# A change to a kernel

A Trainium2 kernel in raw Bass. Each change is traced through the code before it is run; then its result is given, and at the end why.

## The inputs

From the reference program:

~~~python
D_MODEL = 1024
BATCH = 1
SEQ = 256
DEPTH = 2
N_MEM = 256
RMS_EPS = 1e-6
MAX_POS_OFFSET = 1024
MASK_VALUE = -1e30
SSM_GROUPS = 32
SSM_GROUP_CH = 16
SSM_WIDTH = SSM_GROUPS * SSM_GROUP_CH
SSM_STATE = 64
MLA_HEADS = 8
MLA_Q_RANK = 512
MLA_KV_RANK = 256
MLA_NOPE = 64
MLA_ROPE = 32
MLA_V = 64
MLA_WIDTH = MLA_HEADS * MLA_V
ROPE_THETA = 10000.0
Q_BLOCK = 128
HG_HEADS = 4
HG_DK = 128
HG_DV = 128
HG_WIDTH = HG_HEADS * HG_DK
HG_CHUNK = 64
X_HEADS = 4
X_HEAD_DIM = 128
X_WIDTH = X_HEADS * X_HEAD_DIM
D_FF = -(-(8 * D_MODEL) // (3 * 256)) * 256
N_BRANCH = 3
IN_SPLITS = [SSM_WIDTH, MLA_Q_RANK, MLA_KV_RANK, MLA_ROPE,
             HG_HEADS * HG_DK, HG_HEADS * HG_DK, HG_HEADS * HG_DV, HG_HEADS * HG_DV,
             N_BRANCH * D_MODEL]
D_IN = sum(IN_SPLITS)
HEAD_DIM = 64
SWA_Q_HEADS = 8
SWA_KV_HEADS = 2
WINDOW = 128
BLOCK = 128
DIFF_HEADS = 4
DIFF_QK_DIM = 64
DIFF_V_DIM = 2 * DIFF_QK_DIM
D_FF_2 = ((8 * D_MODEL // 3 + 127) // 128) * 128
EPS = 1e-6
def setup_inputs(seed=0):
    out = dict(first_inputs(seed))
    for name, value in second_inputs(seed + 1).items():
        if name != "x":
            out[name + "_2"] = value
    return out
def setup_inputs(seed=0):
    import zlib
    import numpy as np
    out = dict(_drawn_inputs(seed))
    spreads = {}
    factors = {'ssm_lam_re': 8.0,
     'ssm_lam_im': 2.754,
     'ssm_b_re': 3.882,
     'ssm_b_im': 3.739,
     'ssm_c_re': 3.892,
     'ssm_c_im': 3.839,
     'ssm_log_step': 2.934,
     'mla_q_norm': 6.066,
     'norm_cross': 5.526,
     'norm_mem': 2.714,
     'qn_a_2': 8.0,
     'kn_a_2': 8.0,
     'sink_2': 8.0,
     'qn_b_2': 5.236,
     'kn_b_2': 5.571,
     'lk2_2': 3.676,
     'subln_2': 3.592,
     'g_ffn_2': 3.082,
     'conv_b_2': 4.446}
    for name, (base, spread) in spreads.items():
        noise = np.random.default_rng([zlib.crc32(name.encode()), seed]).standard_normal(out[name].shape)
        drawn = base * np.exp(spread * noise) if base else spread * noise
        out[name] = __import__('jax').numpy.asarray(drawn.astype(out[name].dtype))
    for name, factor in factors.items():
        out[name] = (out[name] * factor).astype(out[name].dtype)
    return out
~~~

## The kernel

This version passes the check below. Parts that the changes do not touch are left out, as marked.

~~~python
import itertools
from contextlib import ExitStack
import numpy as np
import concourse.bass as bass
from concourse import mybir
ALU = mybir.AluOpType
ACT = mybir.ActivationFunctionType
F32 = mybir.dt.float32
F32R = mybir.dt.float32r
I32 = mybir.dt.int32
U8 = mybir.dt.uint8
AX_X = mybir.AxisListType.X
P = 128
S = 256
TT = S // P
DM = 1024
KT = DM // P
DEPTH = 2
EPS = 1e-6
# ... lines 20 to 22 left out
PAIRS = 16
# ... lines 24 to 30 left out
FT = DFF // P
# ... lines 32 to 34 left out
SWQ, SWKV, DFH = 8, 2, 4
HD = 64
QK_UNITS = [[(0, 8, 0)], [(512, 2, 1), (768, 4, 2)], [(1024, 4, 2), (1280, 4, 3)], [(1536, 4, 3)]]
NU = len(QK_UNITS)
RSLOTS = 4
# ... lines 40 to 43 left out
def build(nc, T, out):
    with ExitStack() as ctx:
        def sb(name, shape, dt=F32):
            return ctx.enter_context(nc.sbuf_tensor(name, shape, dt))
        ht_at, _ = nc.bump_sbuf(KT * S * 4)
        ot_at, _ = nc.bump_sbuf(8 * S * 4)
        htl_at, _ = nc.bump_sbuf(KT * S * 4)
        pb_at, _ = nc.bump_sbuf(2048 * 4)
        m_at, _ = nc.bump_sbuf(5760 * 4)
        X = sb("X", [P, TT, DM])
        XN = sb("XN", [P, TT, DM])
        HTH = nc.alloc_sbuf_tensor_at("HTH", [P, KT, S], F32R, offset=ht_at)
        HTF = nc.alloc_sbuf_tensor_at("HTF", [P, KT, S], F32, offset=ht_at)
        HTL = nc.alloc_sbuf_tensor_at("HTL", [P, KT, S], F32R, offset=htl_at)
# ... lines 58 to 60 left out
        M = nc.alloc_sbuf_tensor_at("M", [P, 5760], F32, offset=m_at)
# ... lines 62 to 88 left out
        PAR = sb("PAR", [P, 432])
# ... lines 90 to 92 left out
        HSSQ = sb("HSSQ", [P, 2, 32])
        HRSTD = sb("HRSTD", [P, 2, 32])
        NHALF = sb("NHALF", [P, 64])
# ... lines 96 to 101 left out
        CT = sb("CT", [P, 2, PAIRS, 32])
# ... lines 103 to 108 left out
        SMALL = sb("SMALL", [P, 64])
# ... lines 110 to 120 left out
        sem = Sems()
# ... lines 122 to 163 left out
        ybt = M[:, 512:1536].rearrange("p (t n) -> p t n", t=TT)
# ... lines 165 to 176 left out
        NR2 = 4 * FT
        C2 = NR1
        C3 = C2 + DEPTH * NR2
# ... lines 180 to 207 left out
        split_before = {}
# ... lines 209 to 218 left out
        def wait_full(eng, name, split_to=None):
# ... lines 220 to 249 left out
        def _(pe):
# ... lines 251 to 271 left out
            def freed(*name):
                wait_freed(pe, name)
            def chunk(name, srcs, k, cols, low="dve"):
                n = len(chunks)
                chunks.append((name, srcs, k, cols))
                if low is None:
                    pe.wait_ge(sem[f"w_full{n % RSLOTS}"], raw_full(n))
# ... lines 279 to 385 left out
            def token_row(n):
                pe.wait_ge(sem["rstd"], n + 1)
# ... lines 388 to 492 left out
            def ssm_c(l):
                for c in range(2):
                    ps = begin("cT", l, c)
                    for q in range(4):
                        m = pe.transpose(ps[:, q * P:q * P + P], crow[c][:, q, :, :].rearrange("p a b -> p (a b)"),
                                         IDENT[:, :])
                    end(m, "cT", l, c)
            def ssm_in(l, q):
                if q == 0:
                    freed("bT", l, 0)
                    freed("bT", l, 1)
                freed("u", l, q)
                for j in range(4):
                    ps = begin("bu", l, q, j)
                    for c in range(2):
                        m = pe.matmul(ps[:, c * S:c * S + S], BT[32 * j:32 * j + 32, q, c, :],
                                      UT[32 * j:32 * j + 32, q, :], start=(c == 0), stop=(c == 1),
                                      skip_group_check=True)
                    end(m, "bu", l, q, j)
# ... lines 512 to 550 left out
            for l in range(DEPTH):
# ... lines 552 to 581 left out
                def latent_sums():
                    freed("kv", l, 0)
                    for j in range(2):
                        freed("ql", l, j)
# ... lines 586 to 602 left out
                if l:
                    ssm_in(l, 0)
                ssm_u(3)
                if l:
                    ssm_in(l, 1)
                hf, hq = mixer_in("hf", 1824, 4), mixer_in("hq", 1312, 4)
# ... lines 609 to 622 stand in the diff
                for _ in hq:
                    pass
                ssm_out(l, 0)
                ssm_in(l, 2)
                mixer_tokens("hi", 2336)
                mixer_tokens("hg", 2848)
                if l:
                    ssm_out(l, 1)
                    ssm_in(l, 3)
                for _ in kv:
                    pass
                if l == 0:
                    ssm_out(l, 1)
                    ssm_in(l, 3)
                for _ in ql:
# ... lines 638 to 640 left out
                for j in range(2):
                    freed("ql", l, j)
# ... lines 643 to 679 left out
                for b in range(TT):
                    freed("lev", l, 7, b)
                freed("lev", l, 8, 0)
                for tt in range(TT):
                    freed("hi", l, tt)
# ... lines 685 to 827 left out
            for l in range(DEPTH):
# ... lines 829 to 833 left out
                def qk_T(unit, js):
                    pe.wait_ge(sem["roped2"], NU * l + unit + 1)
                    for j in js:
                        ps = begin("qk2", l, j)
                        for k in range(2):
                            for tt in range(TT):
                                m = pe.transpose(ps[:, k * S + tt * P:k * S + tt * P + P], srcs[2 * j + k](tt), IDENT[:, :])
                        end(m, "qk2", l, j)
                def proj(j, kstep=2):
                    return token_steps(("p2", l, j), "w_in_2", l, HT2, KT, 512 * j, 512 if j < 4 else 256, low=None,
                                       kstep=kstep)
                def window_scores(h):
                    r = 64 * (h % 2)
                    ps = begin("a2", "s", (l, h))
# ... lines 848 to 854 left out
                    end(m, "a2", "s", (l, h))
                def window_probs(h):
                    freed("a2", "s", (l, h))
                    probs_T("a2", (l, h))
                def window_out(h):
                    freed("a2", "t", (l, h))
                    for tt in range(TT):
# ... lines 862 to 864 left out
                        for kt in range(TT):
                            m = pe.matmul(ps[:, h * HD:h * HD + HD], t_buf("a2", h)[:, kt, tt * P:tt * P + P],
                                          proj2[:, kt, 640 + (h // 4) * HD:640 + (h // 4) * HD + HD],
# ... lines 868 to 871 left out
                def diff_scores(h):
                    r = 64 * (h % 2)
                    scores("a2", (l, SWQ + h), qkT[r:r + 64, 6 + h // 2, :], qkT[r:r + 64, 10 + h // 2, :])
                def diff_probs(g):
                    i = SWQ + 2 * g + 1
                    pe.wait_ge(sem["probs"], probs_at["a2", l, i])
                    probs_T("a2", (l, i))
                def diff_out(g):
                    i = SWQ + 2 * g + 1
                    pt = t_buf("a2", i)
                    freed("a2", "t", (l, i))
                    ps = begin("do", l, g)
                    for tt in range(TT):
                        for kt in range(TT):
                            m = pe.matmul(ps[:, tt * P:tt * P + P], pt[:, kt, tt * P:tt * P + P],
                                          proj2[:, kt, 1792 + g * P:1792 + g * P + P],
                                          start=(tt == 0 and kt == 0), stop=(tt == 1 and kt == 1),
                                          skip_group_check=True)
                    end(m, "do", l, g)
                def out_T(tag, src, j):
                    ps = begin(tag, l, j)
                    for k in range(2):
                        for tt in range(TT):
                            m = pe.transpose(ps[:, k * S + tt * P:k * S + tt * P + P],
                                             src[:, tt, (2 * j + k) * P:(2 * j + k) * P + P], IDENT[:, :])
                    end(m, tag, l, j)
                for j in range(3):
                    steps = proj(j)
                    if j == 0:
# ... lines 901 to 911 stand in the diff
                rest = itertools.chain(proj(3), proj(4, kstep=4))
                for h in range(SWQ):
                    window_scores(h)
                    next(rest, None)
                    if h == SWQ - 2:
                        qk_T(2, (4, 5))
                    if h == SWQ - 1:
                        for j in (3, 5):
                            freed("qk2", l, j)
# ... lines 921 to 928 left out
                qk_T(3, (6,))
                diff_scores(2)
                for tt in range(TT):
                    freed("p2", l, 4, tt)
                window_out(SWQ - 1)
                diff_scores(3)
                for tt in range(TT):
# ... lines 936 to 960 stand in the diff
                    freed("do", l, i)
                out_T("ybT", ybt, 1)
                next(mix)
                freed("ybT", l, 1)
                for _ in mix:
# ... lines 966 to 971 left out
        def low_parts(eng, who, done, upto):
            for m in range(done[0], min(upto, len(splits))):
                n, low = splits[m]
                if low == who:
                    width = chunks[n][2] * chunks[n][3]
                    eng.wait_ge(sem["high"], high_done(m))
                    s, v = low_done(m)
                    h = WH[:, m % HSLOTS, 0:width].bitcast(F32)
                    eng.tensor_tensor(WL[:, m % HSLOTS, 0:width], W[:, n % RSLOTS, 0:width], h, ALU.subtract)\
# ... lines 981 to 984 left out
        def _(sp):
# ... lines 986 to 1001 left out
            def later_params():
                for l in range(DEPTH):
                    later(R2[l][0:3 * FT, :], T["conv_w_2"][l].rearrange("j (f p) -> (j f) p", p=P))
                    later(R2[l][3 * FT:4 * FT, :], T["conv_b_2"][l].rearrange("(f p) -> f p", p=P))
                later(POSI[:, :], T["positions"][0].rearrange("(t p) -> p t", p=P),
                      allow_slow_non_contiguous=True)
                def spread(dst, name, n):
                    later(dst, T[name].rearrange("(o l) n -> o l n", o=1).broadcast_to([P, DEPTH, n]))
                spread(GNB[:, :, :], "hg_g_norm", P)
                spread(SINK[:, :, :], "sink_2", SWQ)
                for i, name in enumerate(("lq1_2", "lk1_2", "lq2_2", "lk2_2")):
                    spread(LRAW[:, :, i, :], name, HD)
# ... lines 1014 to 1022 left out
                        for half in range(2):
                            sp.dma_start(crow[c][64 * half:64 * half + 64, :, g, :], src[64 * half:64 * half + 64])\
                                .then_inc(sem["ssm_rows"], 16)
            for n, (name, srcs, k, cols) in enumerate(chunks):
# ... lines 1027 to 1035 stand in the diff
                if n >= RSLOTS:
                    s, v = chunk_release[n - RSLOTS]
                    sp.wait_ge(sem[s], v)
                dst = W[:, n % RSLOTS, 0:k * cols].rearrange("p (k n) -> p k n", k=k)
                part = cols // len(srcs)
                for i, src in enumerate(srcs):
                    sp.dma_start(dst[:, :, i * part:(i + 1) * part], src).then_inc(sem[f"w_full{n % RSLOTS}"], 16)
# ... lines 1043 to 1048 left out
        def _(pool):
            count = [0]
            def link(ins):
                count[0] += 1
                ins.then_inc(sem["pool_chain"], 1)
                pool.wait_ge(sem["pool_chain"], count[0])
            def signal(ins, name, value):
                ins.then_inc(sem[name], 1)
                pool.wait_ge(sem[name], value)
# ... lines 1058 to 1064 left out
            link(pool.memset(NHALF[:, :], -0.5))
            link(pool.memset(ONES[:, :], 1.0))
            link(pool.memset(HALFPI[:, :], TWO_PI / 4))
            link(pool.memset(SMALL[:, :], 0.0))
# ... lines 1069 to 1076 left out
            def norm_rstd(n, halves=True):
                if halves:
                    halves_seen[0] += 1
                    pool.wait_ge(sem["ssq_half"], halves_seen[0])
                    link(pool.tensor_scalar(QSQ[:, :, 0], QSQ[:, :, 0], EPS, None, ALU.add))
                pool.wait_ge(sem["ssq"], n + 1)
                if halves:
                    link(pool.tensor_tensor(SSQ[:, n, :], QSQ[:, :, 0], QSQ[:, :, 1], ALU.add))
                else:
                    link(pool.tensor_scalar(SSQ[:, n, :], SSQ[:, n, :], EPS, None, ALU.add))
                last = pool.tensor_tensor(RSTD[:, n, :], SSQ[:, n, :], NHALF[:, 0:TT], ALU.pow)
# ... lines 1088 to 1090 left out
                signal(last, "rstd", n + 1)
            def rope_angles():
                pool.wait_ge(sem["params_later"], 16 * N_LATER)
                link(pool.tensor_copy(POSF[:, :], POSI[:, :]))
                for tab, posv, inv, half in ((RC1, POSF, INVF1, ROPE // 2), (RC2, TOKI, INVF2, HD // 2)):
# ... lines 1096 to 1107 left out
            def both_parts(m):
                n, _ = splits[m]
                width = chunks[n][2] * chunks[n][3]
                pool.wait_ge(sem[f"w_full{n % RSLOTS}"], raw_full(n))
# ... lines 1112 to 1118 left out
            def split_to(upto):
                for m in range(lows[0], min(upto, len(splits))):
                    if splits[m][1] == "both":
                        both_parts(m)
                        lows[0] = m + 1
                    else:
                        low_parts(pool, "pool", lows, m + 1)
# ... lines 1126 to 1137 left out
            for l in range(DEPTH):
                norm_rstd(nrm, halves=l > 0)
                nrm += 1
                if l == 0:
# ... lines 1142 to 1144 left out
                    for j in range(HD // 2):
                        link(pool.memset(INVF2[:, j:j + 1], float(np.float32(THETA ** (-2 * j / HD) / (2 * np.pi)))))
                    rope_angles()
                wait_freed(pool, ("lssq", l))
                link(pool.tensor_scalar(HSSQ[:, 0, 0:4], HSSQ[:, 0, 0:4], EPS, None, ALU.add))
                signal(pool.tensor_tensor(HRSTD[:, 0, 0:4], HSSQ[:, 0, 0:4], NHALF[:, 0:4], ALU.pow), "lat_rstd", l + 1)
                signal(halves_of(mix_half, HTF, 2, 6), "mix_halves", l + 1)
                split_to(split_before["gate", l, 5, 1])
                pool.wait_ge(sem["y_ready"], 4 * (l + 1))
                signal(halves_of(glu_half, UT, 2), "glu_halves", l + 1)
                split_to(split_before["glu", l, 1, 1, 1])
                wait_full(pool, ("lev", l, 8, 0))
                load_mem()
                split_to(split_before["glu", l, 1, 0, 1])
                norm_rstd(nrm, halves=False)
                nrm += 1
                split_to(split_before["cv", l, 1])
# ... lines 1162 to 1165 left out
                split_to(split_before["xo", l, 1, 1])
# ... lines 1167 to 1171 left out
            for i, name in enumerate(("qn_a_2", "kn_a_2", "qn_b_2", "kn_b_2")):
                spread(QKG[:, :, i, :], name, HD)
# ... lines 1174 to 1180 left out
            link(pool.affine_select(out=MASK[:, :, :], in_=MASK[:, :, :], compare_op=ALU.is_ge, fill=NEG,
                                    base=128, pattern=[[P, TT], [-1, S]], channel_multiplier=1))
            signal(pool.affine_select(out=MASK[:, :, :], in_=MASK[:, :, :], compare_op=ALU.is_ge, fill=NEG,
                                    base=128, pattern=[[-P, TT], [1, S]], channel_multiplier=-1), "band", 1)
# ... lines 1185 to 1190 stand in the diff
                    link(pool.tensor_scalar(v, v, 1.0 / P, EPS, ALU.mult, ALU.add))
                    signal(pool.tensor_tensor(v, v, NHALF[:, 0:2], ALU.pow), "yb_rstd", DFH * l + g + 1)
                norm_rstd(nrm)
                nrm += 1
        @block.scalar
        def _(act):
            count = [0]
            def link(ins):
                count[0] += 1
                ins.then_inc(sem["act_chain"], 1)
                act.wait_ge(sem["act_chain"], count[0])
            def signal(ins, name, value):
                ins.then_inc(sem[name], 1)
                act.wait_ge(sem[name], value)
# ... lines 1205 to 1214 left out
            def split_to(upto):
                for m in range(highs[0], min(upto, len(splits))):
                    n, who = splits[m]
                    if who == "both":
                        continue
                    width = chunks[n][2] * chunks[n][3]
                    act.wait_ge(sem[f"w_full{n % RSLOTS}"], raw_full(n))
                    if m >= HSLOTS:
                        s, v = split_release[m - HSLOTS]
                        act.wait_ge(sem[s], v)
                    signal(copy(WH[:, m % HSLOTS, 0:width], W[:, n % RSLOTS, 0:width]), "high", high_done(m))
                highs[0] = max(highs[0], upto)
            def full(*name):
                wait_full(act, name, split_to)
            def norm_sums(n, src, squares=XN):
# ... lines 1230 to 1233 left out
                signal(ins, "ssq", n + 1)
            def sum_of(n, version, *which):
                for i in which:
# ... lines 1237 to 1242 left out
                    if i == 3:
                        signal(ins, "ssq", n + 1)
            def norm_in(n, name, l, version):
                base = split_before[(*version, *bank_order[-1])]
# ... lines 1247 to 1266 left out
            def norm_rows(n, src, dst=XN):
                split_to(ahead(("hT", n, 0)) - 1)
                act.wait_ge(sem["rstd"], n + 1)
# ... lines 1270 to 1284 left out
            def evict(dst, *name, width=512, func=ACT.Copy, scale=1.0, split=True):
                wait_full(act, name, split_to if split else None)
                free_after(act.activation(dst, bank(name)[:, 0:width], func, scale=scale), *name)
# ... lines 1288 to 1290 left out
            def exps(tag, m, i):
                act.wait_ge(sem["row_max"], map_at[tag, *m])
                if tag == "cross":
                    n = 4 * m[0] + 2
                    ps = bank((tag, "s", m))
                    for tt in range(TT):
                        ins = act.activation(p_buf(tag, i)[:, tt, :], ps[:, tt * S:tt * S + S], ACT.Exp,
                                             bias=NMX[:, i % 4, tt:tt + 1], scale=RSTD[:, n, tt:tt + 1],
                                             accum_out=SUM[:, i % 4, tt:tt + 1])
                        if tt < TT - 1:
                            link(ins)
                    free_after(ins, tag, "s", m)
                    return
                if tag == "a2":
                    if i < SWQ:
                        link(act.activation(SINKE[:, i, :], NMX[:, i, :], ACT.Exp, bias=SINK[:, m[0], i:i + 1]))
                    ps = bank((tag, "s", m))
                    for tt in range(TT):
                        ins = act.activation(p_buf(tag, i)[:, tt, :], ps[:, tt * S:tt * S + S], ACT.Exp,
                                             bias=NMX[:, i, tt:tt + 1], accum_out=SUM[:, i, tt:tt + 1])
                        if tt < TT - 1:
                            link(ins)
                    free_after(ins, tag, "s", m)
                    return
                ins = None
                for tt in range(TT):
                    if ins is not None:
                        link(ins)
                    p = p_buf(tag, i)[:, tt, :]
                    ins = act.activation(p, p, ACT.Exp, bias=NMX[:, i % 4, tt:tt + 1], accum_out=SUM[:, i % 4, tt:tt + 1])
                signal(ins, "exps", HEADS * m[0] + i + 1)
# ... lines 1322 to 1379 left out
            def setup_states():
                act.wait_ge(sem["sst"], 1)
                link(act.activation(SST[:, 2, :], SST[:, 2, :], ACT.Exp))
                link(act.activation(SMALL[:, 20:28], SMALL[:, 20:28], ACT.Exp))
# ... lines 1384 to 1394 left out
            for l in range(DEPTH):
# ... lines 1396 to 1402 left out
                else:
                    split_to(split_before["ffd", l - 1, 1, 1])
# ... lines 1405 to 1410 left out
                def take_kv():
# ... lines 1412 to 1417 left out
                    evict(krtok, "kv", l, "kr", width=2 * ROPE)
# ... lines 1419 to 1426 left out
                def take_hi():
                    for tt in range(TT):
                        evict(HV[:, tt, :], "hi", l, tt)
                def take_hg():
                    for tt in range(TT):
                        evict(HG[:, tt, :], "hg", l, tt, func=ACT.Silu)
                if l == 0:
                    evict(RB, "rb", mix_norm, width=S)
                for q in range(2):
                    tables(l, q)
                if l:
                    evict(RB, "rb", mix_norm, width=S)
                    tables(l, 2)
                    take_bu(l, 0)
                    tables(l, 3)
# ... lines 1442 to 1450 stand in the diff
                    evict(two(HQ, j), "hq", l, j, func=ACT.Silu)
                take_bu(l, 2)
                if l == 0:
# ... lines 1454 to 1463 left out
                evict(HSSQ[:, 0, 0:4], "lssq", l, width=4)
                act.wait_ge(sem["lat_rstd"], l + 1)
                for part, width in ((0, 512), (1, 256)):
                    for tt in range(TT):
                        evict(qtok[:, tt, part * 512:part * 512 + width], "uq", l, part, tt, width=width,
                              scale=HRSTD[:, 0, tt:tt + 1])
                for half in range(2):
                    for tt in range(TT):
# ... lines 1472 to 1476 left out
                        link(copy(kt[:, :, 0:NOPE], ps[:, :, 0:NOPE], HRSTD[:, 0, 2 + tt:3 + tt]))
                        free_after(copy(vt, ps[:, :, NOPE:P], HRSTD[:, 0, 2 + tt:3 + tt]), *name)
# ... lines 1479 to 1489 left out
                def gate(n):
                    for tt in range(TT):
                        evict(gates[:, tt, n * 512:n * 512 + 512], "gate", l, n, tt, func=ACT.Sigmoid)
# ... lines 1493 to 1508 left out
                def glu_gate(h):
                    for tt in range(TT):
                        if 4 * l + 2 * h + tt >= 2:
                            act.wait_ge(sem["glu_used"], 4 * l + 2 * h + tt - 1)
                        evict(PB[:, 1024 + 512 * tt:1536 + 512 * tt], "glu", l, h, 1, tt, func=ACT.Sigmoid)
# ... lines 1514 to 1579 left out
            split_to(split_before["ffd", DEPTH - 1, 1, 1])
            final_gain = lambda k: PAR[:, CFIN + k:CFIN + k + 1]
# ... lines 1582 to 1591 left out
            for l in range(DEPTH):
                if l:
                    own_gain = lambda k: gain("g_attn_2", l, k, KT)
                    split_to(split_before["f2d", l - 1, 1, 1])
# ... lines 1596 to 1599 left out
                else:
# ... lines 1601 to 1604 left out
                    signal(ins, "ssq", nrm + 1)
                act.wait_ge(sem["rstd"], nrm + 1)
                roots = RSTD[:, nrm, :]
                nrm += 1
                def take_proj(j):
                    for tt in range(TT):
                        width = 512 if j < 4 else 256
                        if j < NU:
                            wait_full(act, ("p2", l, j, tt))
                            if NU * l + j >= 2:
                                act.wait_ge(sem["qk_ssq"], NU * l + j - 1)
                            n = 64 * sum(u[1] for u in QK_UNITS[j]) if j == NU - 1 else 512
                            signal(act.activation(sq2[j % 2][:, tt, 0:n], bank(("p2", l, j, tt))[:, 0:n], ACT.Square,
                                                  scale=roots[:, tt:tt + 1]), "qk_sq", 2 * (NU * l + j) + tt + 1)
                        evict(proj2[:, tt, 512 * j:512 * j + width], "p2", l, j, tt, width=width,
                              scale=roots[:, tt:tt + 1], split=False)
                def take_qk(*js):
                    for j in js:
                        evict(two(qkT, j), "qk2", l, j, split=False)
                def out_squares(g):
                    full("do", l, g)
                    ps = bank(("do", l, g))
                    link(act.activation(SCR[:, 0:P], ps[:, 0:P], ACT.Square, accum_out=YSSQ[:, g, 0:1]))
                    signal(act.activation(SCR[:, 0:P], ps[:, P:2 * P], ACT.Square, accum_out=YSSQ[:, g, 1:2]),
                           "yb_sq", DFH * l + g + 1)
                def diff_exps(g):
                    for i in (SWQ + 2 * g, SWQ + 2 * g + 1):
                        exps("a2", (l, i), i)
                def take_diff(g):
                    i = SWQ + 2 * g + 1
                    take_PT("a2", (l, i), i)
# ... lines 1636 to 1643 stand in the diff
                    if h == 3:
                        take_proj(3)
                    if h == 5:
                        take_proj(4)
                    if h == SWQ - 2:
                        take_qk(4, 5)
                    if h >= 1:
                        take_PT("a2", (l, h - 1), h - 1, split=False)
                exps("a2", (l, SWQ), SWQ)
                take_PT("a2", (l, SWQ - 1), SWQ - 1, split=False)
# ... lines 1654 to 1664 stand in the diff
                diff_exps(3)
                out_squares(1)
                take_diff(2)
                out_squares(2)
                take_diff(3)
                high_of(4, 2, "ybT", l, 0)
                out_squares(3)
                split_to(out_base + 7)
                high_of(6, 2, "ybT", l, 1)
                split_to(out_base + 8)
                norm_in(nrm, "g_ffn_2", l, ("wo2", l))
                evict(RB, "rb", nrm, width=S)
# ... lines 1677 to 1680 left out
                for f in range(FT):
                    split_to(ahead(("f2", l, f)))
                    act.wait_ge(sem["g_scaled"], FT * aff_no("f2", l) + f + 1)
                    wcol = lambda j: PAR[:, C2 + l * NR2 + j * FT + f:C2 + l * NR2 + j * FT + f + 1]
# ... lines 1685 to 1694 left out
        def _(dve):
            count = [0]
            def link(ins):
                count[0] += 1
                ins.then_inc(sem["dve_chain"], 1)
                dve.wait_ge(sem["dve_chain"], count[0])
            def signal(ins, name, value):
                ins.then_inc(sem[name], 1)
                dve.wait_ge(sem[name], value)
# ... lines 1704 to 1708 left out
            def split_to(upto):
                low_parts(dve, "dve", lows, upto)
# ... lines 1711 to 1713 left out
            ts_ = dve.tensor_scalar
            stt = dve.scalar_tensor_tensor
            ht_count = [0]
            def norm_rows(n, src, dst=XN):
                dve.wait_ge(sem["rstd"], n + 1)
                for h in range(2):
                    cols = slice(512 * h, 512 * h + 512)
                    signal(ts_(dst[:, 1, cols], src[:, 1, cols], RSTD[:, n, 1:2], None, ALU.mult), "xn_dve",
# ... lines 1722 to 1800 left out
            def low_of(k, n, *name, at=0, dst=(HTH, HTL)):
                lows_done[0] += 1
                part = lambda t: t[:, at + k:at + k + n, :].rearrange("p a b -> p (a b)")
                split_to(max(split_before[name], ahead(name) - 1))
                dve.wait_ge(sem["in_high"], lows_done[0])
                free_after(tt_(part(dst[1]), bank(name)[:, 0:n * S], part(dst[0]).bitcast(F32), ALU.subtract), *name)
            def rsqrt(y, x, t, it):
                link(ts_(it, x.bitcast(I32), 1, None, ALU.logical_shift_right))
                link(ts_(y.bitcast(I32), it, -1.0, float(0x5f3759df), ALU.mult, ALU.add))
                for _ in range(3):
                    link(tt_(t, y, y, ALU.mult))
                    link(tt_(t, t, x, ALU.mult))
                    link(ts_(t, t, -0.5, 1.5, ALU.mult, ALU.add))
                    ins = tt_(y, y, t, ALU.mult)
                    if _ < 2:
                        link(ins)
                return ins
# ... lines 1818 to 1820 left out
            def row_max(tag, m, i, scale, mask, sink=None):
                wait_full(dve, (tag, "s", m), None if tag == "a2" and i < SWQ + 4 else split_to)
# ... lines 1823 to 1850 left out
            def normalize(tag, m, i):
                if tag == "cross":
                    wait_freed(dve, (tag, "s", m))
                else:
                    dve.wait_ge(sem["exps"], HEADS * m[0] + i + 1)
# ... lines 1856 to 1868 left out
            for i, m in enumerate(LEVELS):
                link(ts_(PB[:, P:2 * P], IOTAF[:, :], float(m), None, ALU.is_ge))
                link(stt(LEVM[:, i + 1, :], IOTAF[:, :], float(2 * m), PB[:, P:2 * P], ALU.is_lt, ALU.mult))
            link(dve.tensor_copy(LEVM[:, 0, :], IDENT[:, :]))
            d = SMALL[:, 16:20]
            e = SMALL[:, 20:28].rearrange("p (l h) -> p l h", l=2)
            st = lambda r: SST[:, r, :]
            def phases(l, q):
                part = slice(4 * q, 4 * q + 4)
                c, n = cosT[:, part, :], sinT[:, part, :]
                for j in range(4):
                    th = SST[:, 6, 16 * l + 4 * q + j:16 * l + 4 * q + j + 1]
                    ins = ts_(c[:, j, :], TIME[:, :], th, None, ALU.mult)
# ... lines 1882 to 1884 left out
                link(ts_(n, c, MAGIC, MAGIC, ALU.add, ALU.subtract))
# ... lines 1886 to 1889 left out
            def setup_states():
                wait_freed(dve, ("par",))
                lre, lim = PAR[:, C3:C3 + 32], PAR[:, C3 + 32:C3 + 64]
# ... lines 1893 to 1896 left out
                link(ts_(st(6), st(6), 1.0 / (2 * np.pi), None, ALU.mult))
                turns_fold(st(6), st(7))
                link(ts_(st(7), st(6), 0.25, None, ALU.is_gt))
                link(tt_(st(4), st(6), st(7), ALU.subtract))
                link(dve.tensor_copy(st(5), st(6)))
                lb0 = PAR[:, at_row["hg_lb"]:at_row["hg_lb"] + 4]
                lb1 = PAR[:, at_row["hg_lb"] + 4:at_row["hg_lb"] + 8]
# ... lines 1904 to 1906 left out
            def setup_steps():
                lre, lim = PAR[:, C3:C3 + 32], PAR[:, C3 + 32:C3 + 64]
                dve.wait_ge(sem["sst_act"], 1)
                link(tt_(st(4), st(4), st(2), ALU.mult))
                link(ts_(st(4), st(4), -1.0, None, ALU.add))
# ... lines 1912 to 1917 left out
                link(tt_(st(9), st(5), lim, ALU.mult))
                link(tt_(st(8), st(8), st(9), ALU.add))
                link(tt_(st(12), st(8), st(7), ALU.mult))
                link(tt_(st(8), st(5), lre, ALU.mult))
# ... lines 1922 to 1927 stand in the diff
                    link(tt_(e[:, l, :], e[:, l, :], d, ALU.mult))
                link(tt_(LBND[:, 0, 0, :], e[:, 0, :], e[:, 0, :], ALU.subtract))
                link(tt_(d, e[:, 0, :], e[:, 1, :], ALU.add))
                link(tt_(LBND[:, 1, 0, :], d, e[:, 0, :], ALU.subtract))
                for l in range(2):
                    link(ts_(LBND[:, l, 1, :], LBND[:, l, 0, :], -1.0, 1.0, ALU.mult, ALU.add))
# ... lines 1934 to 1940 left out
            def lambdas():
                dve.wait_ge(sem["act_setup"], 1)
                for l in range(DEPTH):
                    link(tt_(LAM[:, l, 2:3], LAM[:, l, 1:2], LAM[:, l, 0:1], ALU.subtract))
# ... lines 1945 to 1951 stand in the diff
                tmp = SCR[:, :]
                for g in range(2):
                    if g + 1 not in steps:
# ... lines 1955 to 1957 left out
                    dst = lambda c: CT[rows, c, :, 16 * g:16 * g + 16]
# ... lines 1959 to 1995 left out
            for l in range(DEPTH):
                def take_u(q):
                    wait_full(dve, ("u", l, q))
                    free_after(tt_(UT[:, q, :], bank(("u", l, q))[:, 0:S], RB, ALU.mult), "u", l, q)
                mix_gain = lambda k: gain("norm_mix", l, k, KT)
                if l == 0:
# ... lines 2002 to 2007 stand in the diff
                for _ in phases(l, 2 if l else 0):
                    pass
                wait_freed(dve, ("rb", nrm))
                take_u(0)
                take_u(1)
# ... lines 2013 to 2025 stand in the diff
                ssm_states(l, 0)
                if l == 0:
                    ssm_weights(0)
                    for q in range(2, 4):
                        for _ in phases(l, q):
# ... lines 2031 to 2034 left out
                    ssm_y(l, 0)
                ssm_states(l, 2)
                ssm_y(l, 1)
# ... lines 2038 to 2043 stand in the diff
                    wait_freed(dve, ("hq", l, j))
                for h in range(HGH):
                    link(ts_(hD[:, h, :], HK[:, h, :], LBND[:, l, 1, h:h + 1], LBND[:, l, 0, h:h + 1], ALU.mult, ALU.add))
                link(ts_(HK[:, :, :], hD, -1.0, 1.0, ALU.mult, ALU.add))
                signal(ts_(hD, hD, 2.0 ** -64, None, ALU.max), "hk_ready", l + 1)
# ... lines 2049 to 2083 left out
                def rope(tt):
# ... lines 2085 to 2090 left out
                    for v, o, nh in ((q, NOPE, HEADS), (kr, 0, 1)):
                        cs = RC1[:, tt, 0:1, :].broadcast_to([P, nh, ROPE // 2])
                        sn = RC1[:, tt, 1:2, :].broadcast_to([P, nh, ROPE // 2])
                        x1, x2 = v[:, :, o:o + 16], v[:, :, o + 16:o + 32]
                        ta = SCR[:, 0:16 * nh].rearrange("p (h c) -> p h c", c=16)
                        tb = SCR[:, 128:128 + 16 * nh].rearrange("p (h c) -> p h c", c=16)
# ... lines 2097 to 2173 left out
                for j in range(4):
                    low_of(2 * j, 2, "mg", l, j)
                add_halves(nrm, "norm_cross", l, ("wo", l))
                nrm += 1
                dve.wait_ge(sem["rstd"], nrm)
                for h in range(XH + 3):
# ... lines 2180 to 2183 left out
                    if h >= 3:
                        low_of(h - 3, 1, "co", l, h - 3, at=4)
# ... lines 2186 to 2198 left out
            link(tt_(PAR[:, CFIN:CFIN + KT], PAR[:, CFIN:CFIN + KT], gain_cols("g_attn_2", 0, KT), ALU.mult))
            add_whole(nrm + 1, HT2, lambda k: PAR[:, CFIN + k:CFIN + k + 1], ("ffd", DEPTH - 1), RSTD[:, nrm - 1, :])
            dve.wait_ge(sem["rstd"], nrm + 1)
# ... lines 2202 to 2208 left out
            for l in range(DEPTH):
                link(ts_(SUBLN[:, l, :], SUBLN[:, l, :], 1.0 - LINIT[l], None, ALU.mult))
                for kind in (0, 2):
                    link(ts_(QKG[:, l, kind, :], QKG[:, l, kind, :], HD ** -0.5, None, ALU.mult))
            link(ts_(NSINK[:, :, :], SINK[:, :, :], -1.0, None, ALU.mult))
            for l in range(DEPTH):
# ... lines 2215 to 2222 left out
                def norm_rope(u):
                    parts = QK_UNITS[u]
                    nh = 8 if u < NU - 1 else sum(x[1] for x in parts)
                    ssq, rstd = HSSQ[:, u % 2, 0:TT * nh], HRSTD[:, u % 2, 0:TT * nh]
                    dve.wait_ge(sem["qk_sq"], 2 * (NU * l + u + 1))
# ... lines 2228 to 2236 stand in the diff
                        v = proj2[:, :, c0:c0 + n * HD].rearrange("p t (h d) -> p t h d", d=HD)
                        h0 = (c0 - 512 * u) // HD
                        r = rstd.rearrange("p (t h o) -> p t h o", t=TT, o=1)[:, :, h0:h0 + n, :]
                        link(tt_(v, v, r.broadcast_to([P, TT, n, HD]), ALU.mult))
                    for c0, n, kind in parts:
                        yield
                        v = proj2[:, :, c0:c0 + n * HD].rearrange("p t (h d) -> p t h d", d=HD)
# ... lines 2244 to 2255 left out
                        if n == 2:
                            for c in range(2):
                                link(dve.tensor_copy(kdup[:, :, :, c * HD:c * HD + HD], v))
                    signal(ins, "roped2", NU * l + u + 1)
                def max_of(i):
                    row_max("a2", (l, i), i, 1.0, None, sink=NSINK[:, l, i:i + 1] if i < SWQ else None)
                def window_norm():
                    for h in range(SWQ):
                        wait_freed(dve, ("a2", "s", (l, h)))
                    link(tt_(SUM[:, 0:SWQ, :], SUM[:, 0:SWQ, :], SINKE[:, :, :], ALU.add))
                    link(dve.reciprocal(SUM[:, 0:SWQ, :], SUM[:, 0:SWQ, :]))
                    for tt in range(TT):
                        wait_full(dve, ("so", l, tt))
                        r = SUM[:, 0:SWQ, tt:tt + 1].broadcast_to([P, SWQ, HD])
                        free_after(tt_(yat[:, tt, :].rearrange("p (h d) -> p h d", d=HD),
                                       bank(("so", l, tt))[:, :].rearrange("p (h d) -> p h d", d=HD), r, ALU.mult),
                                   "so", l, tt)
                def diff_mix(g):
                    i = SWQ + 2 * g
                    for j in (i, i + 1):
                        wait_freed(dve, ("a2", "s", (l, j)))
                    link(dve.reciprocal(SUM[:, i:i + 2, :], SUM[:, i:i + 2, :]))
                    link(ts_(SUM[:, i + 1, :], SUM[:, i + 1, :], LAM[:, l, 2:3], None, ALU.mult))
                    p1, p2 = p_buf("a2", i), p_buf("a2", i + 1)
                    for tt in range(TT):
                        link(ts_(p2[:, tt, :], p2[:, tt, :], SUM[:, i + 1, tt:tt + 1], None, ALU.mult))
                        ins = stt(p2[:, tt, :], p1[:, tt, :], SUM[:, i, tt:tt + 1], p2[:, tt, :], ALU.mult, ALU.add)
                        if tt == 0:
                            link(ins)
                    signal(ins, "probs", probs_at["a2", l, i + 1])
                def diff_norm(g):
                    dve.wait_ge(sem["yb_rstd"], DFH * l + g + 1)
                    ps = bank(("do", l, g))
                    for tt in range(TT):
                        ins = stt(ybt[:, tt, g * P:g * P + P], ps[:, tt * P:tt * P + P], YSSQ[:, g, tt:tt + 1],
                                  SUBLN[:, l, :], ALU.mult, ALU.mult)
                        if tt == 0:
                            link(ins)
                    free_after(ins, "do", l, g)
                for u in range(2):
                    for _ in norm_rope(u):
                        pass
                rest = itertools.chain(norm_rope(2), norm_rope(3))
                for h in range(SWQ):
                    max_of(h)
                    next(rest, None)
                for _ in rest:
# ... lines 2303 to 2322 stand in the diff
                diff_norm(2)
                diff_norm(3)
                split_to(split_before["p2", l, 4, TT - 1] + 7)
                low_of(6, 2, "ybT", l, 1)
                split_to(split_before["p2", l, 4, TT - 1] + 8)
# ... lines 2328 to 2334 left out
                def taps(f):
                    dve.wait_ge(sem["conv_mid"], FT * l + f + 1)
                    g = bank(("f2", l, f))[:, 0:S]
                    wcol = lambda j: PAR[:, C2 + l * NR2 + j * FT + f:C2 + l * NR2 + j * FT + f + 1]
# ... lines 2339 to 2365 left out
~~~

## The check

Each version is built for the chip and then run in the instruction-level simulator with its race detector on. The run must end, and the outputs must be finite and agree with the reference within bounds. A version can fail by a data race, a semaphore race, a deadlock, NaN or inf, wrong values, a read of memory that it has not written, or a refusal by the build. The simulator fills memory that was never written with NaN and refuses most reads of bytes that still belong to an earlier tile. The race detector takes semaphore waits and drains, with what follows from them, as order. Queue order serves between TensorE's matmuls and transposes, except in the row-tile case below; on another engine it does not order a compute instruction's write after an earlier compute instruction's read, whatever the distance. It also counts as data races, when nothing orders them, two engines on one PSUM bank and 32-partition quadrant, reads included; two matmuls from different row tiles of one tiling mode into one bank and quadrant; and two Pool instructions in which different Q7 cores both read or both write the same 16 partitions, the cores being counted from each operand's start partition. A wait on an engine's compute instruction covers its earlier compute instructions. Most reads of SBUF or PSUM bytes last written under another tensor's name are refused, padding included.

## Change 1, to the kernel above

~~~diff
--- before.py
+++ after.py
@@ -609,14 +609,14 @@
                 kv, ql = mixer_in("kv", 1024, 2, extra=ROPE), mixer_in("ql", 512, 4)
                 if l == 0:
                     ssm_b(0)
+                    ssm_in(l, 0)
+                    ssm_in(l, 1)
+                    ssm_c(0)
                     pe.wait_ge(sem["params_later"], 16 * N_LATER)
                     ps = begin("par2")
                     for c in range(DEPTH):
                         m = pe.transpose(ps[:, c * NR2:(c + 1) * NR2], R2[c][0:NR2, :], IDENT[0:NR2, 0:NR2])
                     end(m, "par2")
-                    ssm_in(l, 0)
-                    ssm_in(l, 1)
-                    ssm_c(0)
                 pe.wait_ge(sem["mix_scaled"], l + 1)
                 for _ in hf:
                     pass
@@ -901,11 +901,14 @@
                         next(steps)
                         for i in range(2, 4):
                             raw_T(nrm - 1, i, ("f2d", l - 1) if l else ("ffd", DEPTH - 1))
+                    if j == 2:
+                        for _ in range(3):
+                            next(steps)
+                        qk_T(1, (2, 3))
                     for _ in steps:
                         pass
                     if j == 1:
                         qk_T(0, (0, 1))
-                qk_T(1, (2, 3))
                 for j in range(3):
                     freed("qk2", l, j)
                 pe.wait_ge(sem["band_high"], 1)
@@ -936,25 +939,26 @@
                     freed("so", l, tt)
                 for j in range(2):
                     out_T("yaT", yat, j)
-                diff_probs(0)
                 mix = wide_steps(("wo2", l), "w_out_2", l, HT, 8, after=nrm)
-                for j in (4, 6):
-                    freed("qk2", l, j)
+                for j in range(2):
+                    freed("yaT", l, j)
                 for g in range(DFH):
+                    next(mix)
+                    if g:
+                        diff_out(g - 1)
+                    diff_probs(g)
+                    if g == 0:
+                        for j in (4, 6):
+                            freed("qk2", l, j)
                     if g < 2:
                         diff_scores(2 * g + 4)
                         diff_scores(2 * g + 5)
-                    if g == 0:
-                        for j in range(2):
-                            freed("yaT", l, j)
-                    next(mix)
-                    if g == DFH - 1:
-                        for i in range(2):
-                            freed("do", l, i)
-                        out_T("ybT", ybt, 0)
-                    diff_out(g)
-                    if g < DFH - 1:
-                        diff_probs(g + 1)
+                for i in range(2):
+                    freed("do", l, i)
+                out_T("ybT", ybt, 0)
+                diff_out(DFH - 1)
+                freed("ybT", l, 0)
+                next(mix)
                 freed("ybT", l, 0)
                 next(mix)
                 for i in range(2, DFH):
@@ -1027,9 +1031,10 @@
                 if n == 1:
                     first_params()
                 if n == RSLOTS:
-                    later_params()
                     sp.wait_ge(sem["consts"], 2)
                     ssm_rows(0)
+                elif n == RSLOTS + 2:
+                    later_params()
                 elif name == ("ff", 0, 0) and chunks[n - 1][0] != name:
                     sp.wait_ge(sem["rows_zero"], 1)
                     ssm_rows(1)
@@ -1185,6 +1190,12 @@
             for l in range(DEPTH):
                 norm_rstd(nrm, halves=l > 0)
                 nrm += 1
+                for u in range(NU):
+                    n = TT * (8 if u < NU - 1 else sum(x[1] for x in QK_UNITS[u]))
+                    v = HSSQ[:, u % 2, 0:n]
+                    pool.wait_ge(sem["qk_ssq"], NU * l + u + 1)
+                    link(pool.tensor_scalar(v, v, 1.0 / HD, EPS, ALU.mult, ALU.add))
+                    signal(pool.tensor_tensor(HRSTD[:, u % 2, 0:n], v, NHALF[:, 0:n], ALU.pow), "qk_root", NU * l + u + 1)
                 for g in range(DFH):
                     pool.wait_ge(sem["yb_sq"], DFH * l + g + 1)
                     v = YSSQ[:, g, :]
@@ -1442,9 +1453,9 @@
                     take_bu(l, 1)
                 if l == 0:
                     ssm_weights(0)
-                    evict(PAR[:, C2:C3], "par2", width=DEPTH * NR2)
                     take_bu(l, 0)
                     take_bu(l, 1)
+                    evict(PAR[:, C2:C3], "par2", width=DEPTH * NR2)
                 for j in range(2):
                     evict(two(HK, j), "hf", l, j, func=ACT.Sigmoid)
                 for j in range(2):
@@ -1636,8 +1647,8 @@
                 take_proj(0)
                 take_proj(1)
                 take_qk(0, 1)
+                take_qk(2, 3)
                 take_proj(2)
-                take_qk(2, 3)
                 exp_table()
                 for h in range(SWQ):
                     exps("a2", (l, h), h)
@@ -1654,11 +1665,13 @@
                 take_qk(6)
                 exps("a2", (l, SWQ + 1), SWQ + 1)
                 out_base = split_before["p2", l, 4, TT - 1]
-                split_to(out_base + 2)
+                split_to(out_base + 1)
+                exps("a2", (l, SWQ + 2), SWQ + 2)
                 for j in range(2):
                     high_of(2 * j, 2, "yaT", l, j)
+                exps("a2", (l, SWQ + 3), SWQ + 3)
+                split_to(out_base + 2)
                 take_diff(0)
-                diff_exps(1)
                 diff_exps(2)
                 out_squares(0)
                 take_diff(1)
@@ -1922,6 +1935,7 @@
                 link(tt_(st(9), st(4), lim, ALU.mult))
                 link(tt_(st(8), st(8), st(9), ALU.subtract))
                 link(tt_(st(13), st(8), st(7), ALU.mult))
+            def setup_bounds():
                 link(tt_(d, e[:, 0, :], e[:, 1, :], ALU.add))
                 link(dve.reciprocal(d, d))
                 for l in range(2):
@@ -1945,7 +1959,6 @@
                     link(ts_(LAM[:, l, 2:3], LAM[:, l, 2:3], -LINIT[l], None, ALU.add))
             def ssm_weights(l, steps=range(3)):
                 if 0 in steps:
-                    link(dve.memset(CT[:, :, :, :], 0.0))
                     for c in range(2):
                         full("cT", l, c)
                 cr, ci = st(12)[:, 16 * l:16 * l + 16], st(13)[:, 16 * l:16 * l + 16]
@@ -2002,6 +2015,7 @@
                     wait_freed(dve, ("par0",))
                     for j in (1, 3):
                         whole_cols(nrm, HTLF, mix_gain, j)
+                    link(dve.memset(CT[:, :, :, :], 0.0))
                     setup_states()
                 else:
                     add_whole(nrm, HTLF, mix_gain, ("ffd", l - 1), RSTD[:, nrm - 1, :])
@@ -2013,13 +2027,16 @@
                 for _ in phases(l, 3 if l else 1):
                     pass
                 take_u(2)
+                if l == 0:
+                    take_u(3)
                 for j in range(0, KT // 2, 2):
                     wait_freed(dve, ("hT", nrm, j))
                 for k in range(0, KT, 4):
                     ins = tt_(HTF[:, k:k + 4, :], HTLF[:, k:k + 4, :],
                               RB.rearrange("p (o t) -> p o t", o=1).broadcast_to([P, 4, S]), ALU.mult)
                 signal(ins, "mix_scaled", l + 1)
-                take_u(3)
+                if l:
+                    take_u(3)
                 if l == 0:
                     setup_steps()
                 nrm += 1
@@ -2038,6 +2055,7 @@
                 ssm_states(l, 3)
                 ssm_y(l, 2)
                 if l == 0:
+                    setup_bounds()
                     lambda_sums()
                 for j in range(2):
                     wait_freed(dve, ("hf", l, j))
@@ -2228,9 +2246,8 @@
                     signal(dve.tensor_reduce(ssq.rearrange("p (t h) -> p t h", t=TT),
                                              sq2[u % 2][:, :, 0:nh * HD].rearrange("p t (h d) -> p t h d", d=HD),
                                              AX_X, ALU.add), "qk_ssq", NU * l + u + 1)
-                    link(ts_(ssq, ssq, 1.0 / HD, EPS, ALU.mult, ALU.add))
-                    link(rsqrt(rstd, ssq, SMALL[:, 32:32 + TT * nh], SMALL[:, 48:48 + TT * nh].bitcast(I32)))
                     yield
+                    dve.wait_ge(sem["qk_root"], NU * l + u + 1)
                     for tt in range(TT):
                         wait_freed(dve, ("p2", l, u, tt))
                     for c0, n, kind in parts:
@@ -2303,20 +2320,23 @@
                     pass
                 max_of(SWQ)
                 max_of(SWQ + 1)
+                max_of(SWQ + 2)
                 window_norm()
+                max_of(SWQ + 3)
+                split_to(split_before["p2", l, 4, TT - 1] + 1)
+                for j in range(2):
+                    low_of(2 * j, 2, "yaT", l, j)
                 diff_mix(0)
                 split_to(split_before["p2", l, 4, TT - 1] + 2)
-                for j in range(2):
-                    low_of(2 * j, 2, "yaT", l, j)
-                max_of(SWQ + 2)
-                max_of(SWQ + 3)
+                diff_mix(1)
                 max_of(SWQ + 4)
                 max_of(SWQ + 5)
-                diff_mix(1)
+                diff_norm(0)
                 max_of(SWQ + 6)
                 max_of(SWQ + 7)
-                diff_norm(0)
                 diff_mix(2)
+                diff_norm(1)
+                diff_mix(3)
                 diff_norm(1)
                 diff_mix(3)
                 low_of(4, 2, "ybT", l, 0)
~~~

### Trace

1. Hunks in order.
   - PE, mixer: `ssm_in(0,0)`, `ssm_in(0,1)` and `ssm_c(0)` move ahead of the `params_later` wait and `par2`.
   - PE: `qk_T(1, (2, 3))` moves inside `proj(2)`, after three steps.
   - PE, second block: order of `mix`, `diff_out`, `diff_probs`, `diff_scores` and `out_T("ybT", ...)`; banks `do`, `a2`, `ybT`.
   - SP: `later_params()` moves from n=4 to n=6.
   - Pool: new roots loop on `HSSQ` and `HRSTD`, semaphores `qk_ssq` and `qk_root`.
   - ACT: `par2` eviction after `take_bu`; `take_qk(2, 3)` before `take_proj(2)`; `exps` for heads SWQ+2 and SWQ+3 placed around the `yaT` high parts.
   - DVE: `setup_bounds` split off and called later; `CT` memset earlier; `take_u(3)` earlier for l=0; `norm_rope` waits on `qk_root`; the differential-attention sequence is reordered.

2. PE mixer and ACT `par2`. PE order is now bu(0,0), bu(0,1), cT, par2. ACT order is `take_bu(l, 0)`, `take_bu(l, 1)`, `evict(... "par2")`. Does either engine wait for the other's later item? ACT takes bu before par2, as PE produces it, and cT is read in `ssm_weights`. `ssm_in(0,0)` waits on bT being freed, which never depended on par2. No cycle appears in the printed lines.

3. SP. At n=6 `later_params()` is issued before that iteration's `chunk_release[2]` wait. Reaching n=6 needs the releases of chunks 0 and 1, and `consts` at 2. The new branch is an `elif` beside n == RSLOTS (4), so both branches run for their own n. `ssm_rows(0)` stays at n=4. PE and Pool still wait for `16 * N_LATER`. Nothing here blocks.

4. `qk_T(1)` inside `proj(2)`. KT=8 with kstep 2 gives four steps, so three are taken and one remains. It waits for `roped2` of unit 1, which needs ACT `take_proj(1)` and its squares. `take_proj(1)` waits on no `qk_ssq`, since NU*0+1 < 2; in layer 1, j=0 and j=1 wait on values 3 and 4, which are layer 0's units. ACT runs `take_qk(2, 3)` before `take_proj(2)`, matching a PE that finishes proj(2) after the transposes. This closes.

5. Pool roots. For u=0, DVE reduces into `HSSQ[:, 0, 0:16]` and signals `qk_ssq` 1. Pool waits for 1, scales with `link`, raises to `NHALF[:, 0:16]` (64 wide, memset) and signals `qk_root` 1. DVE waits for 1 before using `rstd`. Could u=2 overwrite slot 0 while Pool reads it? Unit 0 finishes on DVE only after `qk_root` 1, and u=2 starts after that. Could Pool overwrite `HRSTD` slot 0 while DVE reads it? The multiplies by `r` are linked before DVE signals `qk_ssq` 3. All operands are SBUF, so Pool may touch them. Pool then handles `yb_sq`, which comes after all four units. The removed `rsqrt` result has a producer again. The last unit has 4 heads, so n=8 on both sides.

6. Setup on DVE. The `CT` memset precedes `setup_states()`, is linked, and comes before every `ssm_weights` write. `setup_bounds()` runs before the `LBND` reads in `hD`, and its `e` comes from the ACT Exp that `setup_steps` already waits for through `sst_act`. `take_u(3)` before `mix_scaled`: PE issues `ssm_u(3)` ahead of the `mix_scaled` wait, so no cycle. Whether omitted lines reuse `SMALL[:, 16:28]` in between cannot be seen.

7. Differential section, deadlock question. PE waits `freed("yaT")`. DVE reaches `low_of(... "yaT")` after `max_of(SWQ + 3)`, whose scores PE issued before `window_out` finished. ACT gives `high_of` after `exps` SWQ+2, whose maximum DVE takes before `window_norm`. Then g=0: `next(mix)`, `diff_probs(0)`, scores 4 and 5. g=1: `next(mix)`, `diff_out(0)`, which ACT `take_diff(0)` feeds; `out_squares(0)` then feeds DVE `diff_norm(0)`, placed before `max_of(SWQ + 6)`. PE has no need of those maxima before `diff_out(0)`. No cycle.

8. The DVE sequence after the hunk, context lines included, reads to its end: `diff_norm(0)`, `max_of(SWQ + 6)`, `max_of(SWQ + 7)`, `diff_mix(2)`, `diff_norm(1)`, `diff_mix(3)`, `diff_norm(1)`, `diff_mix(3)`, `low_of(4, 2, "ybT", l, 0)`. Are the two pairs really both there? The hunk adds one pair and keeps the other as context. Its header says 20 old and 23 new lines, and 23 lines are reached only with both pairs. So `diff_norm(1)` and `diff_mix(3)` each run twice per layer.

9. Second `diff_norm(1)`. Its wait on `yb_rstd` for 4*l+2 is already met. It reads `bank(("do", l, 1))`, which the first call's `free_after(ins, "do", l, 1)` gave back, and writes `ybt[:, tt, 128:256]` again. PE reads those bytes in `out_T("ybT", ybt, 0)` (j=0, k=1 covers columns 128 to 255). PE's waits before it include `freed("do", l, 0)`, met by `diff_norm(0)`, and `freed("do", l, 1)`, met by the first call, plus `diff_probs(3)`, met by the first `diff_mix(3)`. Nothing makes PE wait for the second call, and DVE waits on nothing PE signals after those transposes. The write and the transposes' reads are unordered, although the bytes would be equal.

10. Second `diff_mix(3)`. i=14. The first run ends with `signal(ins, "probs", probs_at["a2", l, 15])`. PE's `diff_probs(3)` waits for exactly that value and transposes `p_buf("a2", 15)`. The second run has `wait_freed` on scores 14 and 15, already met, then writes `p2[:, tt, :]` in place. It has no wait on the PE transposes, so this too is a read and a write without order. The values would change as well: `dve.reciprocal` inverts `SUM[:, 14:16, :]` a second time and `p2` is scaled again.

11. Semaphores. The second run raises `probs` once more than `probs_at` plans, so in layer 1 a planned value would be reached one mix early. The second `free_after` likewise appears to give the bank back twice; its body is left out, so whether the builder objects or another engine's increments share that counter is not known. The `probs` increments all come from DVE in one sequence, so the extra one alone is a premature release, hence another data race, more than a semaphore race.

12. Weighing. Layer 0 meets the `ybt` write of step 9 and the `p2` writes of step 10 against PE reads on every schedule, since no wait relates them. Wrong values (step 10) follow only where the run gets past the detector. A refusal by unseen bookkeeping in `free_after`, or a semaphore complaint, is possible but rests on unseen lines. The forecast is a data race from the duplicated `diff_norm(1)` and `diff_mix(3)`.

Verdict before the run: it fails with a data race (chance of passing: 3 in 100).

### Result

The version failed with a data race.

~~~text
PsumBankConflict: PSUM bank conflict (core 0): PE WRITE(bank7) and the earlier DVE READ(bank7) both use PSUM bank 7, partitions 0-31, and nothing orders them: the earlier instruction is DVE instruction #1249 and engine PE is only synchronized with DVE instructions through #1248.
Prior Instruction I-19399 : DVE TensorScalarPtr wait:S[yb_rstd]>=2 out=[dt.float32@M_53_set+640:[[5760, 128], [1, 128]]] in=[dt.float32@bank7_set:[[512, 128], [1, 128]], dt.float32@YSSQ_set+2:[[8, 128], [1, 1]], dt.float32@BT_set+512:[[1024, 128], [1, 128]]] op0=AluOpType.mult reverse0=False op1=AluOpType.mult reverse1=False apply_transpose=False is_tensor_scalar_addr=False is_scalar_tensor_tensor=True is_tensor_tensor_scan=False negate_second_output=False  update:S[dve_chain]++1
Current Instruction I-6851 :  PE Matmult wait:S[bank_free7]>=60 out=[dt.float32@bank7_set:[[512, 128], [1, 128]]] in=[dt.float32@IDENT_set:[[128, 128], [1, 128]], dt.float32@M_53_set+512:[[5760, 128], [1, 128]]] start_tensor_calc=True stop_tensor_calc=True is_transpose=True tile_size=(128, 128) tile_position=(0, 0) 
~~~

## Trying a fix

Steps 8 and 9: DVE #1249, `yb_rstd` >= 2, M+640, is the second `diff_norm(1)` reading bank7; PE, synchronized through #1248, transposes M+512 there. One pair must go. The PE tail likewise doubles `freed("ybT", l, 0)` and `next(mix)`, so likely a step consumes `ybT` 1 early.

~~~diff
--- before.py
+++ after.py
@@ -958,6 +958,4 @@
                 out_T("ybT", ybt, 0)
                 diff_out(DFH - 1)
-                freed("ybT", l, 0)
-                next(mix)
                 freed("ybT", l, 0)
                 next(mix)
@@ -2338,6 +2336,4 @@
                 diff_norm(1)
                 diff_mix(3)
-                diff_norm(1)
-                diff_mix(3)
                 low_of(4, 2, "ybT", l, 0)
                 diff_norm(2)
~~~

With one call each, the bank is freed after its only normalization and `probs` counts as planned. PE again takes four `mix` steps in the loop, one after `ybT` 0 and one after the `ybT` 1 transposes, as the passing kernel did. The failing run already reached the `ybT` 0 transposes in layer 0, so a deadlock before them is unlikely. What remains is the tail, layer 1 and the hidden split and bank schedule. Chance of passing: 88 in 100.

The patched version passed the check.

The run confirms that dropping the second `diff_norm(1)`, `diff_mix(3)` pair and the extra PE pair together passes; the patched version was not run on a chip. The DVE hunk cures the fault and gives up nothing the change set out to do. The PE hunk rests on the left-out `wide_steps`, as "likely" admits, and no run tested it alone. It restores the earlier count of `next(mix)` calls.

## Why change 1 failed

The deciding rule comes from the check: two engines on one PSUM bank and 32-partition quadrant need an order, reads included. Before the change, one `diff_norm(1)` per layer made its last read of the bank before `free_after(ins, "do", l, g)`, and PE's wait for the freed bank covered it. After it, the second call read the bank again behind that release, and no wait of PE covered this read.

A chip would be at risk too. The Trainium skill's page "PSUM — Partial Sum Buffer" says overlapping accesses raise `PSUM_COLLISION` with mostly wrong read data. Even without overlap, a late read would find transposed `ybt` data in the bank (not run).

The trace in hindsight. The forecast of a data race was right. Step 8, the duplicated pair, decided it. Step 9 saw that the second call reads a bank that the first "gave back", but pursued the `ybt` bytes; the first reported pair is the bank itself. Its remark that "the bytes would be equal" need not hold: once PE has written the transposes into the bank, the second call would read other data.

Step 7 is false where it says the scores for `max_of(SWQ + 3)` were "issued before `window_out` finished": the code has `window_out(SWQ - 1)` and then `diff_scores(3)`. Its no-cycle finding does not hang on this.

Step 7 also stops before the duplicated PE lines `freed("ybT", l, 0)` and `next(mix)`. Step 4's four steps rest on the left-out `token_steps`. The runs leave open step 11's doubt about counts, the second faults of steps 9 and 10, and whether the PE duplicate fails by itself; the patched version has neither duplicate.

To carry over. When a hunk moves calls within an engine's sequence, read the new sequence with its context lines for a call left twice, and check whether the first copy's `free_after` or `signal` already lets another engine use the PSUM bank or the buffer that the second copy still reads or writes.
